# A change to a kernel

A Trainium2 kernel in raw Bass. Each change is traced through the code before it is run; then its result is given, and at the end why.

## The inputs

From the reference program:

~~~python
D_MODEL = 1024
BATCH = 1
SEQ = 512
DEPTH = 1
N_MIXERS = 2
N_ATTN_LAYERS = (DEPTH + N_MIXERS - 1) // N_MIXERS
N_FOURIER_LAYERS = DEPTH // N_MIXERS
N_DIFF_HEADS = 8
DIFF_HEAD_DIM = D_MODEL // N_DIFF_HEADS // 2
DIFF_V_DIM = 2 * DIFF_HEAD_DIM
Q_BLOCK = 128
N_FOURIER_GROUPS = 4
FOURIER_GROUP_DIM = D_MODEL // N_FOURIER_GROUPS
N_EXPERT_GROUPS = 4
EXPERTS_PER_GROUP = 4
N_EXPERTS = N_EXPERT_GROUPS * EXPERTS_PER_GROUP
EXPERT_TOP_K = 2
D_EXPERT = D_MODEL // 2
N_ADA = 6
ADA_INIT_SCALE = 0.5
EPS = 1e-6
DEPTH_2 = 2
N_ATTN_HEADS = 8
HEAD_DIM = D_MODEL // 16
ATTN_DIM = N_ATTN_HEADS * HEAD_DIM
FORGET_BIAS_MEAN = 3.0
POOL_WINDOWS = (2, 4, 8, 16)
N_POOL_GROUPS = len(POOL_WINDOWS)
POOL_GROUP_DIM = D_MODEL // 8
POOL_DIM = N_POOL_GROUPS * POOL_GROUP_DIM
EVEN_IN_DIM = 3 * ATTN_DIM + N_ATTN_HEADS + POOL_DIM
EVEN_MIX_DIM = ATTN_DIM + POOL_DIM
CONV_DIM = D_MODEL
CONV_WIDTH = 31
D_FF = 2816
FFN_CONV_WIDTH = 3
N_EVEN = (DEPTH_2 + 1) // 2
def setup_inputs(seed=0):
    out = dict(first_inputs(seed))
    for name, value in second_inputs(seed + 1).items():
        if name != "x":
            out[name + "_2"] = value
    return out
def setup_inputs(seed=0):
    import zlib
    import numpy as np
    out = dict(_drawn_inputs(seed))
    spreads = {}
    factors = {'norm_mix': 5.969,
     'norm_ffn': 4.306,
     'attn_lam_q1': 200.0,
     'attn_lam_k1': 53.16,
     'attn_lam_q2': 8.0,
     'attn_lam_k2': 8.0,
     'attn_subln': 6.316,
     'router_group_b': 8.0,
     'router_expert_b': 8.0,
     'even_q_norm_g_2': 6.118,
     'even_k_norm_g_2': 4.964,
     'odd_dw_b_2': 3.254,
     'odd_ln_b_2': 6.627,
     'ffn_conv_b_2': 3.172}
    for name, (base, spread) in spreads.items():
        noise = np.random.default_rng([zlib.crc32(name.encode()), seed]).standard_normal(out[name].shape)
        drawn = base * np.exp(spread * noise) if base else spread * noise
        out[name] = __import__('jax').numpy.asarray(drawn.astype(out[name].dtype))
    for name, factor in factors.items():
        out[name] = (out[name] * factor).astype(out[name].dtype)
    return out
~~~

## The kernel

This version passes the check below. Parts that the changes do not touch are left out, as marked.

~~~python
from contextlib import ExitStack
import concourse.bass as bass
from concourse import mybir
F32 = mybir.dt.float32
F32R = mybir.dt.float32r
I32 = mybir.dt.int32
U32 = mybir.dt.uint32
ALU = mybir.AluOpType
ACT = mybir.ActivationFunctionType
AX = mybir.AxisListType
P = 128
T = 512
NT = T // P
D = 1024
KC = D // P
H = 8
DH = 64
NE = 16
NG = 4
# ... lines 20 to 22 left out
FC = FF // P
WIN = (2, 4, 8, 16)
TAPS = 31
SLOTS = 4
AHEAD = 2
# ... lines 28 to 33 left out
POOL_TAPS = 10
# ... lines 35 to 40 left out
        self.at, self.n = {}, 0
# ... lines 42 to 47 left out
CONST = Cols([("ident", P), ("before", P), ("upto", P), ("dist", 2 * T - P), ("causal", P),
# ... lines 49 to 55 left out
class Stream:
    def __init__(self, sem, name, src, raw, hi, lo, continues=None, groups=0):
        self.src, self.raw, self.hi, self.lo, self.groups = src, raw, hi, lo, groups
# ... lines 59 to 66 left out
    def load(self, sp, i, c, src_i=None):
# ... lines 68 to 70 left out
        src = self.src[j:j + 1, s] if isinstance(j, int) else self.src[bass.ds(j, 1), s]
        sp.wait_ge(self.lo_done, i * SLOTS + (c + 1))
        sp.dma_start(self.raw[:, s, :], src).then_inc(self.loaded[s], 16)
    def split_hi(self, act, i, c):
# ... lines 75 to 78 left out
        act.activation(self.hi[:, s, :], self.raw[:, s, :], ACT.Copy).then_inc(self.hi_done, 1)
    def split_lo(self, dve, i, c):
        s = c % SLOTS
        i = i + self.groups
        dve.wait_ge(self.hi_done, i * SLOTS + (c + 1))
        dve.tensor_tensor(self.lo[:, s, :], self.raw[:, s, :], self.hi[:, s, :].bitcast(F32),
                          ALU.subtract).then_inc(self.lo_done, 1)
# ... lines 86 to 92 left out
def build(nc, a, out):
    ctx = ExitStack()
    with ctx:
        def sb(name, shape, dt=F32, stack=ctx):
            return stack.enter_context(nc.sbuf_tensor(name, shape, dt))
        def sem(name):
            return ctx.enter_context(nc.semaphore(name))
        const = sb("const", [P, CONST.n])
        param = sb("param", [P, PARAM.n])
        x = sb("x", [P, KC, T])
        h_hi = sb("h_hi", [P, KC, T], F32R)
        h_lo = sb("h_lo", [P, KC, T], F32R)
# ... lines 105 to 107 left out
        tmp = sb("tmp", [P, 4, T])
        ones = sb("ones", [P, P])
# ... lines 110 to 151 left out
        with ExitStack() as st:
            k2 = sb("k2", [P, KC, T], stack=st)
            with ExitStack() as st2:
                qk_sq = sb("qk_sq", [P, KC, T], stack=st2)
# ... lines 156 to 164 stand in the diff
            wf_lo = sb("wf_lo", [P, KC, H], F32R, stack=st)
            nck = sb("nck", [P, 2, T], stack=st)
            hd2_qk = sb("hd2_qk", [P, 2, 2, T], stack=st)
            hd2_v = sb("hd2_v", [P, 2, NT, P], stack=st)
            pt2 = sb("pt2", [P, 2, NT, P], stack=st)
            qk_r = sb("qk_r", [P, KC, NT, 2], stack=st)
            qk_std = sb("qk_std", [P, KC, NT, 2], stack=st)
            fl = sb("fl", [P, 5, NT * H], stack=st)
            cq = sb("cq", [P, NT, H], stack=st)
            gain_q = sb("gain_q", [P, 1], stack=st)
            fix16 = sb("fix16", [P, 2, 16], stack=st)
# ... lines 176 to 214 left out
        ps = ctx.enter_context(nc.psum_tensor("ps", [P, 8, T], F32))
        SSQ, RB = 7, 6
        def C(name, i=0, w=None):
            s = CONST[name]
            return const[:, s] if w is None else const[:, s.start + i:s.start + i + w]
        def PR(name, i=0, w=None):
            s = PARAM[name]
            return param[:, s] if w is None else param[:, s.start + i:s.start + i + w]
        def PR_at(name, i, per=1, off=0):
            s = PARAM[name]
            at = i * per + (s.start + off)
# ... lines 226 to 228 left out
        sb_ = Stream(sem, "b", a["w_b"], raw, w_hi, w_lo)
# ... lines 230 to 239 left out
        t_done, hhi_done, hlo_done = sems("t_done hhi_done hlo_done")
# ... lines 241 to 255 left out
        w2_in, q2_done, q2_sq, q2_ssq, q2_std, q2_r, q2_rrep, q2_rb, k2_done = sems(
            "w2_in q2_done q2_sq q2_ssq q2_std q2_r q2_rrep q2_rb k2_done")
        v2_done, u2_zero, u2_done, wf_hi_done, wf_done = sems("v2_done u2_zero u2_done wf_hi_done wf_done")
        f_mm, f_step, f_exp, f_cum, f_turned, c_rows_done = sems("f_mm f_step f_exp f_cum f_turned c_rows_done")
        win_step, win_done, mix_step, mixed_done, pool_mm = sems("win_step win_done mix_step mixed_done pool_mm")
        g_hd, g_ck, g_nck, g_s, g_free, g_nm, g_exp, g_r, g_p = sems(
            "g_hd g_ck g_nck g_s g_free g_nm g_exp g_r g_p")
# ... lines 263 to 270 left out
        def _(sp):
            sp.dma_start(const[:], a["const"]).then_inc(in_const, 16)
# ... lines 273 to 303 left out
        def _(act):
# ... lines 305 to 340 left out
            with act.Fori(0, 2 * H // SLOTS) as i:
                for c in range(SLOTS):
                    sa.split_hi(act, i, c + AHEAD)
                    sa.multiplied(act, i, c)
                    act.activation(qk[:, bass.ds(i * SLOTS + c, 1)], ps[:, c % 2:c % 2 + 1], ACT.Copy,
                                   scale=const[:, bass.ds(i * SLOTS + (c + CONST["qkscale"].start), 1)])\
# ... lines 347 to 355 left out
            def exps(i, t):
                for half in range(2):
                    act.wait_ge(nm_ready, i * 8 + (t + 1))
                    act.activation(at_p[:, t % 2 * 2 + half], at_p[:, t % 2 * 2 + half], ACT.Exp,
                                   bias=at_nm[:, t % 2, half:half + 1],
# ... lines 361 to 387 left out
            act.activation(o_std[:], o_ssq[:], ACT.Sqrt, bias=C("eps"), scale=1.0 / P).then_inc(o_std_done, 1)
            for k in range(KC):
                act.wait_ge(o_tr, k + 1)
                act.activation(h_hi[:, k], ps[:, k % 4], ACT.Copy, scale=subln[:, 0:1]).then_inc(hhi_done, 1)
# ... lines 392 to 400 left out
            act.activation(r44[:, 1], r44[:, 0], ACT.Exp).then_inc(route_exp, 1)
            act.wait_ge(route_sel, 2)
            act.activation(r4[:, 9], r4[:, 8], ACT.Exp).then_inc(route_exp, 1)
# ... lines 404 to 407 left out
            def expert_tokens_hi(n):
                act.wait_ge(e_turned, n + 2)
                act.activation(e_hi[:].rearrange("p (b k) c -> p b (k c)", b=2), ps[:, 0:2], ACT.Copy).then_inc(e_hi_done, 1)
# ... lines 411 to 414 left out
            def hidden_hi(n):
                act.wait_ge(hid_turned, n + 2)
                act.activation(hid_hi[:].rearrange("p f c -> p (f c)"), ps[:, 4], ACT.Copy).then_inc(hid_hi_done, 1)
            def evict_y(i, c, n):
                sm.multiplied(act, i, c)
                act.wait_ge(y_free, n + 1)
                act.activation(e_y[:].rearrange("p (b c) -> p b c", b=2), ps[:, 5:7], ACT.Copy).then_inc(y_evicted, 1)
# ... lines 422 to 458 left out
            act.activation(wf_hi[:], w_f[:], ACT.Copy).then_inc(wf_hi_done, 1)
            for c in range(AHEAD):
                sb_.split_hi(act, 0, c)
            hi_parts(2 * KC)
            with act.Fori(0, 2) as i:
                for c in range(SLOTS):
                    sb_.split_hi(act, i, c + AHEAD)
                    sb_.multiplied(act, i, c)
                    act.activation(k2[:, bass.ds(i * SLOTS + c, 1)], ps[:, c % 2:c % 2 + 1], ACT.Copy).then_inc(q2_done, 1)
                    act.wait_ge(q2_done, i * SLOTS + (2 + c + 1))
                    act.activation(qk_sq[:, bass.ds(i * SLOTS + c, 1)], k2[:, bass.ds(i * SLOTS + c, 1)], ACT.Square)\
                       .then_inc(q2_sq, 1)
            for c in range(SLOTS):
                sb_.split_hi(act, 2, c + AHEAD)
# ... lines 473 to 493 stand in the diff
                    act.wait_ge(g_free, guard)
                act.activation(nck[:, j], ps[:, 2 + j], ACT.Copy).then_inc(g_nck, 1)
            def g_exps(i, t):
                q = t % NT
                n = (q + 1) * P
                act.wait_ge(g_nm, i * 8 + (t + 1))
                act.activation(tmp[:, t % 4, 0:n], tmp[:, t % 4, 0:n], ACT.Exp, bias=at_nm[:, t % 2, 0:1],
                               accum_out=at_sum[:, t % 2, 0:1]).then_inc(g_exp, 1)
            def g_turned(i, t):
# ... lines 503 to 505 left out
                act.activation(pt2[:, t % 2, 0:q + 1].rearrange("p k c -> p (k c)"), ps[:, 4 + t % 2, 0:(q + 1) * P],
                               ACT.Copy).then_inc(g_pt, 1)
            def g_out_hi(i, t):
# ... lines 509 to 511 left out
                dst = h_hi[rows, i:i + 1, cols] if isinstance(i, int) else h_hi[rows, bass.ds(i, 1), cols]
                act.activation(dst, ps[rows, 6 + t % 2:7 + t % 2, 0:P], ACT.Copy).then_inc(g_hi, 1)
# ... lines 514 to 525 left out
            act.sem_inc(g_nck, 2)
            g_neg_c(0, 0, None)
            g_exps(0, 0)
            g_exps(0, 1)
            g_turned(0, 0)
# ... lines 531 to 536 stand in the diff
                hi_parts(t_at)
                with act.Fori(0, 2 * FC // SLOTS) as it:
                    for c in range(SLOTS):
                        p, val = c // 2, c % 2
                        sb_.split_hi(act, it + i0, c0 + c + AHEAD)
                        sb_.multiplied(act, it + i0, c0 + c)
                        act.wait_ge(glo_done, it * 2 + (f * FC + p + 1))
                        act.activation(tmp[:, c], ps[:, c], ACT.Identity,
                                       scale=PR_at("ffn_w", it, 6, 3 * p + (f * 2 + val) * 3 * FC + 2),
                                       bias=PR_at("ffn_b", it, 2, p + (f * 2 + val) * FC)).then_inc(tap0, 1)
                        if val:
                            act.wait_ge(conv_done, it * 4 + (f * 2 * FC + 4 + c))
                            act.activation(tmp[:, c - 1], tmp[:, c - 1], ACT.Silu).then_inc(silu2, 1)
                            act.wait_ge(gv_done, it * 2 + (f * FC + p + 1))
                            act.activation(gv_hi[:, bass.ds(it * 2 + p, 1)], tmp[:, c:c + 1], ACT.Copy).then_inc(ghi_done, 1)
                last = FC if f == 0 else FC - AHEAD
                i1, c1 = i0 + 2 * FC // SLOTS, c0
                with act.Fori(0, FC // SLOTS) as it:
                    for c in range(SLOTS):
                        sb_.split_hi(act, it + i1, c1 + c + AHEAD)
# ... lines 557 to 562 left out
            with act.Fori(0, KC // 2) as it:
                for c in range(SLOTS):
                    sb_.split_hi(act, it + 22, 2 + c + AHEAD)
                    if c % 2:
# ... lines 567 to 571 left out
                        for j in range(PE_TAPS):
                            act.activation(diag[:, p, j], C("ident"), ACT.Copy,
                                           scale=PR_at("dw_w", it, 2 * TAPS, p * TAPS + POOL_TAPS + j))\
                               .then_inc(diag_done, 1)
                        act.wait_ge(glu_done, it * 2 + (2 + p + 1))
                        for j in range(POOL_TAPS):
                            act.wait_ge(part_step, it * (2 * POOL_TAPS) + (p * POOL_TAPS + j + 1))
                            act.activation(prod[:, (p * POOL_TAPS + j) % 4], glu[:, p, j:j + T], ACT.Copy,
                                           scale=PR_at("dw_w", it, 2 * TAPS, p * TAPS + j)).then_inc(prod_done, 1)
            rms_squares(7, ready=0, src=conv, sem=centred)
            rms_std(7)
            for k in range(KC):
                act.wait_ge(t_done, 5 * KC + k + 1)
                act.activation(act_out[:, k], tmp[:, k % 4], ACT.Silu, bias=PR("ln_b", k, 1)).then_inc(ln_silu, 1)
                act.wait_ge(ln_silu, k + 1)
                act.activation(h_hi[:, k], act_out[:, k], ACT.Copy).then_inc(hhi_done, 1)
# ... lines 588 to 590 left out
        def _(pe):
# ... lines 592 to 606 left out
            def parts_made(k, at):
                pe.wait_ge(hlo_done, at + k + 1)
# ... lines 609 to 615 left out
            def product_t(dst, w, k, t, first, last):
                hi, lo = w
                tok = slice(t * P, (t + 1) * P)
                pe.matmul(dst, h_hi[:, k, tok], hi, start=first, stop=False, skip_group_check=True)
                pe.matmul(dst, h_lo[:, k, tok], hi, start=False, stop=False, skip_group_check=True)
                return pe.matmul(dst, h_hi[:, k, tok], lo, start=False, stop=last, skip_group_check=True)
# ... lines 622 to 656 left out
            pe.matmul(ps[:, RB, 0:2], ones[0:DH, :], lam_prod[0:DH, :], start=True, stop=True,
                      skip_group_check=True).then_inc(lam_mm, 1)
# ... lines 659 to 737 left out
            first = True
            for t in range(NT):
                for j in range(t + 1):
                    pe.matmul(ps[:, RB, t * NE:(t + 1) * NE], C("before") if j == t else ones[:], r16[:, 0, j],
                              start=first, stop=(j == t), skip_group_check=True)
                    first = False
# ... lines 744 to 769 left out
            def expert_down(i, c0, n):
                pe.wait_ge(hid_lo_done, n + 2)
                pe.wait_ge(y_evicted, n + 1)
                for f in range(FEC):
                    sm.ready(pe, i, c0 + f)
                    for half in range(2):
                        hi, lo = sm.parts(c0 + f, half, T)
                        dst = ps[:, 5 + half]
# ... lines 778 to 797 left out
            with pe.Fori(0, n_rounds) as r:
                with pe.Fori(0, NE // 2) as m:
                    for s in range(2):
                        pe.wait_ge(onehot_done, r * NE + m * 2 + (s + 1))
                        for t in range(NT):
                            last = pe.matmul(ps[:, SSQ, bass.ds(m * 8 + s * 4, 4)], onehot[:, s, t],
                                             tok_table[:, t, bass.ds(m * 2 + s, 1)], start=(t == 0), stop=(t == NT - 1),
                                             skip_group_check=True)
# ... lines 806 to 824 left out
            for k in range(KC):
                if k >= 4:
                    pe.wait_ge(x_new, KC + k - 3)
                for t in range(NT):
                    last = pe.transpose(ps[:, k % 4, t * P:(t + 1) * P], y_tok[:, 0, t, k * P:(k + 1) * P], C("ident"))
# ... lines 830 to 834 left out
            with pe.Fori(0, 2) as i:
# ... lines 836 to 843 left out
            for c in range(SLOTS):
                sb_.ready(pe, 2, c)
                for k in range(2):
                    for t in range(NT):
# ... lines 848 to 853 stand in the diff
                    pe.wait_ge(q2_done, 2 + KC)
                else:
                    pe.wait_ge(u2_done, c - 1)
# ... lines 857 to 900 stand in the diff
                pe.matmul(ps[:, 2 + bank], ones[0:H, :], rows, start=True, stop=True, skip_group_check=True)\
                  .then_inc(g_ck, 1)
            def g_scores(i, t):
                j, q = t % 8 // NT, t % NT
# ... lines 905 to 908 left out
                pe.matmul(ps[:, t % 2, 0:(q + 1) * P], hd2_qk[d, j, 0, q * P:(q + 1) * P],
                          hd2_qk[d, j, 1, 0:(q + 1) * P], start=True, stop=False, skip_group_check=True)
                pe.matmul(ps[:, t % 2, q * P:(q + 1) * P], C("ident"), C("causal"), start=False, stop=True,
                          skip_group_check=True).then_inc(g_s, 1)
            def g_turn(i, t):
                pe.wait_ge(g_p, i * 8 + (t + 1))
                pe.wait_ge(g_pt, i * 8 + (t + 1))
                for k in range(t % NT + 1):
                    last = pe.transpose(ps[:, 4 + t % 2, k * P:(k + 1) * P], tmp[:, t % 4, k * P:(k + 1) * P], C("ident"))
                last.then_inc(g_tr, 1)
            def g_values(i, t):
# ... lines 920 to 922 left out
                for k in range(q + 1):
                    last = pe.matmul(ps[:, 6 + t % 2, 0:P], hd2_v[:, j, k], pt2[:, t % 2, k], start=(k == 0),
                                     stop=(k == q), skip_group_check=True)
                last.then_inc(g_o, 1)
            def g_pe(i, more):
                for t in range(8):
# ... lines 929 to 932 left out
                    if more or t + 2 < 8:
                        g_scores(i, t + 2)
                    if more or t + 1 < 8:
                        g_turn(i, t + 1)
# ... lines 937 to 943 stand in the diff
            g_scores(0, 0)
            g_scores(0, 1)
            g_turn(0, 0)
            with pe.Fori(0, H // 2 - 1) as i:
                g_pe(i, True)
            g_pe(H // 2 - 1, False)
            def project(i, c0, x_at, norm, h_at=0):
                for m in range(KC):
                    sb_.ready(pe, i, c0 + m)
# ... lines 953 to 966 stand in the diff
                    for c in range(SLOTS):
                        sb_.ready(pe, it + i0, c0 + c)
                        pe.wait_ge(conv_done, it * 4 + (f * 2 * FC + c + 1))
                        for k in range(KC):
                            if c == 0:
                                parts_made(k, h_at)
# ... lines 973 to 977 left out
                def down(i, c, k, first, last_k):
                    sb_.ready(pe, i, c)
                    for m in LAST_FIRST:
                        last = product(ps[:, m], sb_.parts(c, m), None, first, last_k, gv_hi[:, k], gv_lo[:, k])
# ... lines 982 to 1027 left out
        def _(dve):
            def rms_spread(n, mean=False):
                if mean:
                    dve.wait_ge(sq_free, 4 + KC * (n + 1))
                    dve.tensor_scalar(rstd[:], ps[:, SSQ, 0:NT], 1.0 / D, None, ALU.mult).then_inc(rstd_done, 1)
                else:
                    dve.wait_ge(std_done, n + 1 - (n > MEAN))
                    dve.reciprocal(rstd[:], std[:]).then_inc(rstd_done, 1)
# ... lines 1036 to 1038 left out
            def normalise(h_at, gain, bias=None):
# ... lines 1040 to 1042 left out
                def lo(k):
                    dve.wait_ge(hhi_done, h_at + k + 1)
# ... lines 1045 to 1049 left out
                    ins.then_inc(hlo_done, 1)
# ... lines 1051 to 1056 left out
            dve.memset(ones[:], 1.0).then_inc(ones_done, 1)
# ... lines 1058 to 1190 left out
            def over(ap, axis, shape):
                return ap.unsqueeze(axis).broadcast_to(shape)
# ... lines 1193 to 1218 left out
            dve.tensor_tensor(r16[:, 0], r16[:, 1], r16[:, 2], ALU.add).then_inc(route_sel, 1)
# ... lines 1220 to 1241 left out
            dve.tensor_scalar(iota_r[:], C("iota"), 1.0, None, ALU.add).then_inc(iota_done, 1)
# ... lines 1243 to 1247 left out
            def hidden_lo(n):
                dve.wait_ge(hid_hi_done, n + 1)
                dve.tensor_tensor(hid_lo[:].rearrange("p f c -> p (f c)"), ps[:, 4],
                                  hid_hi[:].bitcast(F32).rearrange("p f c -> p (f c)"), ALU.subtract).then_inc(hid_lo_done, 1)
# ... lines 1252 to 1275 left out
            with dve.Fori(0, n_rounds) as r:
                with dve.Fori(0, NE // 2) as m:
                    for s in range(2):
                        dve.wait_ge(slots_done, r * NE + m * 2 + (s + 1))
                        dve.wait_ge(iota_done, r + 1)
                        dve.tensor_tensor(onehot[:, s], pos1[:, :, bass.ds(m * 2 + s, 1)].broadcast_to([P, NT, P]),
                                          over(iota_r[:], 1, [P, NT, P]), ALU.is_equal).then_inc(onehot_done, 1)
                dve.wait_ge(slots_done, r * NE + (NE + 2))
                dve.wait_ge(idx_ready, r * (2 * NE) + 1)
                dve.tensor_copy(slot_table[:].rearrange("p e f -> p (e f)"), ps[:, SSQ, 0:4 * NE]).then_inc(slot_idx, 1)
                dve.wait_ge(slot_idx, r * 4 + 1)
                dve.tensor_copy(slot_src[:], slot_table[:, :, 0]).then_inc(slot_idx, 1)
                dve.scalar_tensor_tensor(out=slot_dst_f[:], in0=slot_table[:, :, 3], scalar=-4096.0,
                                         in1=slot_table[:, :, 1], op0=ALU.mult, op1=ALU.add).then_inc(slot_idx, 1)
                dve.wait_ge(slot_idx, r * 4 + 3)
                dve.tensor_scalar(slot_dst[:], slot_dst_f[:], 4096.0, None, ALU.add).then_inc(slot_idx, 1)
                dve.tensor_scalar(iota_r[:], iota_r[:], float(P), None, ALU.add).then_inc(iota_done, 1)
# ... lines 1293 to 1305 left out
                for c in range(AHEAD, SLOTS):
                    sm.split_lo(dve, r * EXPERT_GROUPS + (EXPERT_GROUPS - 1), c)
            dve.wait_ge(y_loaded, 32)
            for t in range(NT):
                dve.tensor_tensor(y_tok[:, 0, t], y_tok[:, 0, t], y_tok[:, 1, t], ALU.add).then_inc(y_added, 1)
            for k in range(KC):
                dve.wait_ge(y_turned, k + 1)
                dve.scalar_tensor_tensor(out=x[:, k], in0=ps[:, k % 4], scalar=mod[:, 5 * KC + k:5 * KC + k + 1],
                                         in1=x[:, k], op0=ALU.mult, op1=ALU.add).then_inc(x_new, 1)
            rms_spread(2)
            dve.wait_ge(rb_done, 3)
            for k in range(KC):
                dve.scalar_tensor_tensor(out=x[:, k], in0=x[:, k], scalar=PR("norm_final", k, 1), in1=ps[:, RB],
# ... lines 1319 to 1322 left out
            dve.wait_ge(rb_done, 4)
            normalise(2 * KC, lambda k: PR("even_norm", k, 1))
            dve.wait_ge(wf_hi_done, 1)
            dve.tensor_tensor(wf_lo[:], w_f[:], wf_hi[:].bitcast(F32), ALU.subtract).then_inc(wf_done, 1)
# ... lines 1327 to 1335 stand in the diff
                              over(PR("b_f"), 1, [P, NT, H]), ALU.add).then_inc(mix_step, 1)
            dve.wait_ge(mix_step, 1)
            dve.scalar_tensor_tensor(out=fl[:, 1], in0=fl[:, 0], scalar=-1.0, in1=fl[:, 0], op0=ALU.mult, op1=ALU.max).then_inc(f_step, 1)
            dve.wait_ge(f_exp, 1)
            dve.tensor_scalar(fl[:, 2], fl[:, 2], 1.0, None, ALU.add).then_inc(f_step, 1)
# ... lines 1341 to 1383 stand in the diff
                dve.wait_ge(g_nck, i * 2 + (t // NT + 3))
                dve.wait_ge(g_s, i * 8 + (t + 1))
                dve.wait_ge(g_tr, i * 8 + (t + 1))
                dve.memset(carrier[:, t % 2:t % 2 + 1], 0.0)
                dve.tensor_tensor_reduce(out=tmp[:, t % 4, 0:n], in0=ps[:, t % 2, 0:n], in1=nck[:, j, 0:n], scale=1.0,
                                         scalar=-BIG, op0=ALU.add, op1=ALU.max, accum_out=at_m[:, t % 2, 0:1])\
# ... lines 1390 to 1392 left out
                flat = cq[:].rearrange("p t h -> p (t h)")
                c = flat[:, q * H + h:q * H + h + 1] if isinstance(i, int) else flat[:, bass.ds(h + q * H, 1)]
                dve.scalar_tensor_tensor(out=at_nm[:, t % 2, 0:1], in0=at_m[:, t % 2, 0:1], scalar=c, in1=c, op0=ALU.add,
                                         op1=ALU.subtract, reverse1=True).then_inc(g_nm, 1)
            def g_normed(i, t):
                n = (t % NT + 1) * P
                dve.wait_ge(g_exp, i * 8 + (t + 1))
                dve.reciprocal(at_r[:, t % 2, 0:1], at_sum[:, t % 2, 0:1]).then_inc(g_r, 1)
                dve.wait_ge(g_r, i * 8 + (t + 1))
                dve.tensor_scalar(tmp[:, t % 4, 0:n], tmp[:, t % 4, 0:n], at_r[:, t % 2, 0:1], None, ALU.mult)\
                   .then_inc(g_p, 1)
            def g_out_lo(i, t):
                j, q = t // NT, t % NT
                rows, cols = slice(j * DH, (j + 1) * DH), slice(q * P, (q + 1) * P)
                at = slice(i, i + 1) if isinstance(i, int) else bass.ds(i, 1)
                dve.wait_ge(g_hi, i * 8 + (t + 1))
                dve.tensor_tensor(h_lo[rows, at, cols], ps[rows, 6 + t % 2:7 + t % 2, 0:P], h_hi[rows, at, cols].bitcast(F32),
                                  ALU.subtract).then_inc(g_lo, 1)
# ... lines 1411 to 1418 left out
            dve.sem_inc(g_lo, 2)
            g_biased(0, 0)
            g_biased(0, 1)
            g_normed(0, 0)
# ... lines 1423 to 1428 stand in the diff
                    sb_.multiplied(dve, i, c0 + m)
                    dve.tensor_tensor(x[:, m], ps[:, m % 2], x[:, m], ALU.add).then_inc(x_new, 1)
            add_projected(4, 0)
            def ffn_dve(f, n, h_at, i0, c0):
                rms_spread(n)
                dve.wait_ge(rb_done, n + 1)
                normalise(h_at, lambda k: PR("ffn_norm", f * KC + k, 1))
                def lo_part(it, p):
                    dve.wait_ge(ghi_done, it * 2 + (f * FC + p + 1))
                    at = bass.ds(it * 2 + p, 1)
                    dve.tensor_tensor(gv_lo[:, at], tmp[:, 2 * p + 1:2 * p + 2], gv_hi[:, at].bitcast(F32), ALU.subtract)\
                       .then_inc(glo_done, 1)
                with dve.Fori(0, 2 * FC // SLOTS) as it:
                    for c in range(SLOTS):
                        p, val = c // 2, c % 2
                        sb_.split_lo(dve, it + i0, c0 + c + AHEAD)
                        dve.wait_ge(tap0, it * 4 + (f * 2 * FC + c + 1))
                        for tap in (1, 0):
# ... lines 1447 to 1449 left out
                            dve.scalar_tensor_tensor(
                                out=tmp[:, c, back:], in0=ps[:, c, 0:T - back],
                                scalar=PR_at("ffn_w", it, 6, 3 * p + (f * 2 + val) * 3 * FC + tap),
                                in1=tmp[:, c, back:], op0=ALU.mult, op1=ALU.add).then_inc(tap1 if tap else conv_done, 1)
                        if val:
                            dve.wait_ge(silu2, it * 2 + (f * FC + p + 1))
                            dve.wait_ge(conv_done, it * 4 + (f * 2 * FC + 4 + c + 1))
                            dve.tensor_tensor(tmp[:, c], tmp[:, c - 1], tmp[:, c], ALU.mult).then_inc(gv_done, 1)
# ... lines 1458 to 1464 left out
                for n, m in enumerate(LAST_FIRST):
# ... lines 1466 to 1469 left out
                    dve.tensor_tensor(x[:, m], ps[:, m], x[:, m], ALU.add).then_inc(x_new, 1)
# ... lines 1471 to 1479 left out
            def at(ap, q):
                return ap[:, q:q + 1] if isinstance(q, int) else ap[:, bass.ds(q, 1)]
            def merge(q, p, step):
# ... lines 1483 to 1485 left out
                else:
                    dve.wait_ge(merge_step, q * 2 + step)
# ... lines 1488 to 1491 left out
                dve.tensor_tensor(at(conv, q), at(conv, q), part_of, ALU.add)\
                   .then_inc(sq_done if step == 2 else merge_step, 1)
            def conv_pair(it, first):
                for c in range(SLOTS):
                    sb_.split_lo(dve, it + 22, 2 + c + AHEAD)
                    if c % 2:
# ... lines 1498 to 1504 left out
                        for n in range(DVE_TAPS):
                            j = POOL_TAPS + PE_TAPS + n
                            dst = odd[:, p:p + 1] if n % 2 else at(conv, q)
                            src = glu[:, p:p + 1, j:j + T]
# ... lines 1509 to 1528 left out
            for k in range(KC):
                dve.tensor_tensor(conv[:, k], conv[:, k], ps[:, RB], ALU.subtract).then_inc(centred, 1)
# ... lines 1531 to 1537 left out
            for k in range(KC):
                dve.wait_ge(hhi_done, 5 * KC + NG + k + 1)
                dve.tensor_tensor(h_lo[:, k], act_out[:, k], h_hi[:, k].bitcast(F32), ALU.subtract).then_inc(hlo_done, 1)
# ... lines 1541 to 1543 left out
        def _(pool):
# ... lines 1545 to 1595 left out
            with pool.Fori(0, n_rounds) as r:
# ... lines 1597 to 1599 left out
                with pool.Fori(0, NE - 2) as e:
                    gather(r, e + 2, r * (2 * NE) + e * 2 + 4)
                    scatter(r, e, r * (2 * NE) + e * 2 + 5)
                scatter(r, NE - 2, r * (2 * NE) + 2 * NE)
                scatter(r, NE - 1, r * (2 * NE) + (2 * NE + 1))
            pool.wait_ge(scattered, n_rounds * (16 * NE))
            pool.wait_ge(y_turned, KC)
# ... lines 1607 to 1628 stand in the diff
                    settle(j)
                one = (lambda ap, n: ap[:, n]) if isinstance(i, int) else (lambda ap, n: ap[:, bass.ds(n, 1)])
                pool.tensor_copy(hd2_qk[:, j, 0], one(k2, i)).then_inc(g_hd, 1)
                pool.tensor_copy(hd2_qk[:, j, 1], one(k2, i + KC // 2)).then_inc(g_hd, 1)
                pool.tensor_copy(hd2_v[:, j], v2[:, :, bass.ds(i * P, P)]).then_inc(g_hd, 1)
            pool.wait_ge(k2_done, KC)
# ... lines 1635 to 1640 stand in the diff
            pool.wait_ge(x_new, 5 * KC)
            settle(0)
            pool.memset(zero[:], 0.0).then_inc(part_zero, 1)
            pool.wait_ge(part_zero, 1)
            pool.sem_inc(part_done, 2)
            pool.sem_inc(part_step, 4)
            with pool.Fori(0, KC // 2) as it:
                for p in range(2):
                    for j in range(POOL_TAPS):
# ... lines 1650 to 1654 left out
                        pool.tensor_tensor(part[:, p], prod[:, base % 4], zero[:] if j == 0 else part[:, p], ALU.add)\
# ... lines 1656 to 1754 left out
~~~

## The check

Each version is built for the chip and then run in the instruction-level simulator with its race detector on. The run must end, and the outputs must be finite and agree with the reference within bounds. A version can fail by a data race, a semaphore race, a deadlock, NaN or inf, wrong values, a read of memory that it has not written, or a refusal by the build. The simulator fills memory that was never written with NaN and refuses most reads of bytes that still belong to an earlier tile.

## Change 1, to the kernel above

~~~diff
--- before.py
+++ after.py
@@ -156,9 +156,8 @@
             c_rows = sb("c_rows", [P, H, T], stack=st)
             v2 = sb("v2", [P, NT, T], stack=st)
             u2 = sb("u2", [P, NG, 16 + T], stack=st)
-            win = sb("win", [P, 2, 16 + T], stack=st)
+            win = sb("win", [P, NG, 16 + T], stack=st)
             win_tmp = sb("win_tmp", [P, 16 + T], stack=st)
-            mixed = sb("mixed", [P, 2, T], stack=st)
             w_pool = sb("w_pool", [P, NG, P], stack=st)
             w_f = sb("w_f", [P, KC, H], stack=st)
             wf_hi = sb("wf_hi", [P, KC, H], F32R, stack=st)
@@ -473,21 +472,18 @@
             sb_.multiplied(act, 2, SLOTS - 1)
             for t in range(NT):
                 act.activation(v2[:, t], ps[:, 2 + t], ACT.Copy).then_inc(v2_done, 1)
+            act.wait_ge(q2_ssq, 1)
+            act.activation(qk_std[:].rearrange("p k t j -> p (k t j)"), ps[:, SSQ, 0:KC * NT * 2], ACT.Sqrt,
+                           bias=C("eps")).then_inc(q2_std, 1)
+            act.wait_ge(f_step, 2)
+            act.activation(fl[:, 2], fl[:, 1], ACT.Exp, scale=-1.0).then_inc(f_exp, 1)
+            act.wait_ge(f_step, 3)
+            act.activation(fl[:, 3], fl[:, 2], ACT.Ln).then_inc(f_exp, 1)
             act.wait_ge(u2_zero, 1)
             for c in range(SLOTS):
                 sb_.split_hi(act, 3, c + AHEAD)
                 sb_.multiplied(act, 3, c)
                 act.activation(u2[:, c, 16:], ps[:, c % 2], ACT.Copy).then_inc(u2_done, 1)
-            act.wait_ge(f_step, 2)
-            act.activation(fl[:, 2], fl[:, 1], ACT.Exp, scale=-1.0).then_inc(f_exp, 1)
-            act.wait_ge(f_step, 3)
-            act.activation(fl[:, 3], fl[:, 2], ACT.Ln).then_inc(f_exp, 1)
-            act.wait_ge(q2_ssq, 1)
-            act.activation(qk_std[:].rearrange("p k t j -> p (k t j)"), ps[:, SSQ, 0:KC * NT * 2], ACT.Sqrt,
-                           bias=C("eps")).then_inc(q2_std, 1)
-            for c in range(NG):
-                act.wait_ge(pool_mm, c + 1)
-                act.activation(h_hi[:, NG + c], ps[:, 2 + c % 2], ACT.Copy, scale=PR("pool_scale", c, 1)).then_inc(hhi_done, 1)
             def g_neg_c(h, j, guard):
                 act.wait_ge(g_ck, h + 1)
                 if guard is not None:
@@ -531,6 +527,9 @@
             with act.Fori(0, H // 2 - 1) as i:
                 g_act(i, True)
             g_act(H // 2 - 1, False)
+            for c in range(NG):
+                act.wait_ge(pool_mm, c + 1)
+                act.activation(h_hi[:, NG + c], ps[:, 2 + c % 2], ACT.Copy, scale=PR("pool_scale", c, 1)).then_inc(hhi_done, 1)
             split_and_square(sb_, 4, 0, KC, 4, 3 * KC)
             def ffn_act(f, n, t_at, i0, c0):
                 rms_std(n)
@@ -848,6 +847,32 @@
                         last = product_t(ps[:, 2 + t], sb_.parts(c, k, T), 2 * c + k, t,
                                          c == 0 and k == 0, c == SLOTS - 1 and k == 1)
                 last.then_inc(sb_.used, 1)
+            for m in range(KC):
+                pe.wait_ge(q2_sq, m + 1)
+                for t in range(NT):
+                    at = (m * NT + t) * 2
+                    last = pe.matmul(ps[:, SSQ, at:at + 2], qk_sq[:, m, t * P:(t + 1) * P], C("half"), start=True,
+                                     stop=True, skip_group_check=True)
+            last.then_inc(q2_ssq, 1)
+            pe.wait_ge(wf_done, 1)
+            for t in range(NT):
+                for k in range(KC):
+                    last = product_t(ps[:, RB, t * H:(t + 1) * H], (wf_hi[:, k], wf_lo[:, k]), k, t, k == 0, k == KC - 1)
+            last.then_inc(f_mm, 1)
+            def running_sum():
+                pe.wait_ge(f_step, 4)
+                first = True
+                for t in range(NT):
+                    for j in range(t + 1):
+                        last = pe.matmul(ps[:, RB, (NT + t) * H:(NT + t + 1) * H], C("upto") if j == t else ones[:],
+                                         fl[:, 4, j * H:(j + 1) * H], start=first, stop=(j == t), skip_group_check=True)
+                        first = False
+                last.then_inc(f_cum, 1)
+            def turn_sum():
+                pe.wait_ge(f_step, 5)
+                for t in range(NT):
+                    last = pe.transpose(ps[0:H, RB, t * P:(t + 1) * P], cq[:, t], C("ident"))
+                last.then_inc(f_turned, 1)
             for c in range(SLOTS):
                 sb_.ready(pe, 3, c)
                 if c < 2:
@@ -857,44 +882,20 @@
                 for k in range(KC):
                     last = product(ps[:, c % 2], sb_.parts(c, k), k, k == 0, k == KC - 1)
                 last.then_inc(sb_.used, 1)
-            pe.wait_ge(wf_done, 1)
-            for t in range(NT):
-                for k in range(KC):
-                    last = product_t(ps[:, RB, t * H:(t + 1) * H], (wf_hi[:, k], wf_lo[:, k]), k, t, k == 0, k == KC - 1)
-            last.then_inc(f_mm, 1)
-            for m in range(KC):
-                pe.wait_ge(q2_sq, m + 1)
-                for t in range(NT):
-                    at = (m * NT + t) * 2
-                    last = pe.matmul(ps[:, SSQ, at:at + 2], qk_sq[:, m, t * P:(t + 1) * P], C("half"), start=True,
-                                     stop=True, skip_group_check=True)
-            last.then_inc(q2_ssq, 1)
-            pe.wait_ge(f_step, 4)
-            first = True
-            for t in range(NT):
-                for j in range(t + 1):
-                    last = pe.matmul(ps[:, RB, (NT + t) * H:(NT + t + 1) * H], C("upto") if j == t else ones[:],
-                                     fl[:, 4, j * H:(j + 1) * H], start=first, stop=(j == t), skip_group_check=True)
-                    first = False
-            last.then_inc(f_cum, 1)
-            pe.wait_ge(f_step, 5)
-            for t in range(NT):
-                last = pe.transpose(ps[0:H, RB, t * P:(t + 1) * P], cq[:, t], C("ident"))
-            last.then_inc(f_turned, 1)
-            for m in range(KC):
-                pe.wait_ge(q2_rrep, m + 1)
-                if m >= 2:
-                    pe.wait_ge(k2_done, m - 1)
-                for t in range(NT):
-                    last = pe.matmul(ps[:, m % 2, t * P:(t + 1) * P], tmp[:, 2 + m % 2, t * P:(t + 1) * P], C("ident"),
-                                     start=True, stop=True, skip_group_check=True)
-                last.then_inc(q2_rb, 1)
-            for g in range(NG):
-                pe.wait_ge(mixed_done, g + 1)
-                if g >= 2:
-                    pe.wait_ge(hlo_done, 3 * KC + g - 1)
-                pe.matmul(ps[:, 2 + g % 2], w_pool[:, g], mixed[:, g % 2], start=True, stop=True,
-                          skip_group_check=True).then_inc(pool_mm, 1)
+                if c == 0:
+                    running_sum()
+                if c == 1:
+                    turn_sum()
+                for m in (2 * c, 2 * c + 1):
+                    pe.wait_ge(q2_rrep, m + 1)
+                    if m >= 2:
+                        pe.wait_ge(k2_done, m - 1)
+                    else:
+                        pe.wait_ge(v2_done, NT)
+                    for t in range(NT):
+                        last = pe.matmul(ps[:, 4 + m % 2, t * P:(t + 1) * P], tmp[:, 2 + m % 2, t * P:(t + 1) * P],
+                                         C("ident"), start=True, stop=True, skip_group_check=True)
+                    last.then_inc(q2_rb, 1)
             def g_neg_c(h, bank):
                 pe.wait_ge(g_nck, h + 1)
                 rows = c_rows[0:H, h] if isinstance(h, int) else c_rows[0:H, bass.ds(h, 1)]
@@ -937,7 +938,7 @@
                     g_values(i, t)
             pe.sem_inc(g_tr, 4)
             pe.sem_inc(g_o, 2)
-            pe.wait_ge(hlo_done, 3 * KC + NG)
+            pe.wait_ge(u2_done, NG)
             pe.wait_ge(c_rows_done, 1)
             pe.wait_ge(k2_done, KC)
             g_neg_c(0, 0)
@@ -953,14 +954,20 @@
                     if m >= 2:
                         pe.wait_ge(x_new, x_at + m - 1)
                     for k in range(KC):
-                        if m == 0 and h_at:
+                        if m == 0 and h_at + k >= 3 * KC:
                             parts_made(k, h_at)
                         last = product(ps[:, m % 2], sb_.parts(c0 + m, k), k, k == 0, k == KC - 1)
                     last.then_inc(sb_.used, 1)
                     if m >= 2:
                         rms_sum(norm, m - 2)
             pe.wait_ge(g_lo, 2 + NT * H)
-            project(4, 0, 3 * KC, 4)
+            for g in range(NG):
+                pe.wait_ge(mixed_done, g + 1)
+                if g >= 2:
+                    pe.wait_ge(hlo_done, 3 * KC + g - 1)
+                pe.matmul(ps[:, 2 + g % 2], w_pool[:, g], win[:, g, 16:], start=True, stop=True,
+                          skip_group_check=True).then_inc(pool_mm, 1)
+            project(4, 0, 3 * KC, 4, 3 * KC - NG)
             def ffn_pe(f, n, h_at, i0, c0):
                 rms_sums(n, first=KC - 2)
                 with pe.Fori(0, 2 * FC // SLOTS) as it:
@@ -1327,9 +1334,12 @@
             dve.tensor_scalar(gain_q[:], PR("q_norm"), DH ** -0.5, None, ALU.mult).then_inc(f_step, 1)
             for c in range(AHEAD):
                 sb_.split_lo(dve, 0, c)
-            with dve.Fori(0, 4) as i:
+            with dve.Fori(0, 3) as i:
                 for c in range(SLOTS):
                     sb_.split_lo(dve, i, c + AHEAD)
+            dve.wait_ge(q2_std, 1)
+            dve.reciprocal(qk_r[:], qk_std[:]).then_inc(q2_r, 1)
+            dve.wait_ge(q2_r, 1)
             dve.wait_ge(f_mm, 1)
             dve.tensor_tensor(fl[:, 0].rearrange("p (t h) -> p t h", t=NT),
                               ps[:, RB, 0:NT * H].rearrange("p (t h) -> p t h", t=NT),
@@ -1341,43 +1351,29 @@
             dve.wait_ge(f_exp, 2)
             dve.scalar_tensor_tensor(out=fl[:, 4], in0=fl[:, 0], scalar=0.0, in1=fl[:, 3], op0=ALU.min,
                                      op1=ALU.subtract).then_inc(f_step, 1)
-            dve.wait_ge(f_cum, 1)
-            dve.tensor_copy(cq[:].rearrange("p t h -> p (t h)"), ps[:, RB, NT * H:2 * NT * H]).then_inc(f_step, 1)
-            dve.wait_ge(q2_std, 1)
-            dve.reciprocal(qk_r[:], qk_std[:]).then_inc(q2_r, 1)
-            dve.wait_ge(q2_r, 1)
             def qk_spread(m):
                 dve.tensor_copy(tmp[:, 2 + m % 2].rearrange("p (t j c) -> p (t j) c", t=NT, j=2),
                                 over(qk_r[:, m].rearrange("p t j -> p (t j)"), 2, [P, 2 * NT, DH])).then_inc(q2_rrep, 1)
-            dve.wait_ge(f_turned, 1)
-            dve.scalar_tensor_tensor(out=c_rows[0:H], in0=over(ps[0:H, RB], 1, [H, H, T]), scalar=-1.0,
-                                     in1=over(const[0:H, CONST["ident"].start:CONST["ident"].start + H], 2, [H, H, T]),
-                                     op0=ALU.mult, op1=ALU.mult).then_inc(c_rows_done, 1)
             qk_spread(0)
             for m in range(KC):
+                if m % 2 == 0:
+                    sb_.split_lo(dve, 3, m // 2 + AHEAD)
+                if m == 2:
+                    dve.wait_ge(f_cum, 1)
+                    dve.tensor_copy(cq[:].rearrange("p t h -> p (t h)"), ps[:, RB, NT * H:2 * NT * H]).then_inc(f_step, 1)
+                if m == 4:
+                    dve.wait_ge(f_turned, 1)
+                    dve.scalar_tensor_tensor(out=c_rows[0:H], in0=over(ps[0:H, RB], 1, [H, H, T]), scalar=-1.0,
+                                             in1=over(const[0:H, CONST["ident"].start:CONST["ident"].start + H], 2, [H, H, T]),
+                                             op0=ALU.mult, op1=ALU.mult).then_inc(c_rows_done, 1)
                 if m >= 1:
                     dve.wait_ge(q2_rb, m)
                 if m + 1 < KC:
                     qk_spread(m + 1)
                 dve.wait_ge(q2_rb, m + 1)
                 gain = gain_q[:, 0:1] if m < KC // 2 else PR("k_norm")
-                dve.scalar_tensor_tensor(out=k2[:, m], in0=k2[:, m], scalar=gain, in1=ps[:, m % 2], op0=ALU.mult,
+                dve.scalar_tensor_tensor(out=k2[:, m], in0=k2[:, m], scalar=gain, in1=ps[:, 4 + m % 2], op0=ALU.mult,
                                          op1=ALU.mult).then_inc(k2_done, 1)
-            for g in range(NG):
-                dve.wait_ge(win_done, g + 1)
-                w = win[:, g % 2]
-                if g >= 2:
-                    dve.wait_ge(pool_mm, g - 1)
-                dve.scalar_tensor_tensor(out=mixed[:, g % 2, 16:], in0=w[:, 32:], scalar=1.0 / WIN[g],
-                                         in1=u2[:, g, 32:], op0=ALU.mult, op1=ALU.subtract).then_inc(mix_step, 1)
-                dve.tensor_tensor(fix16[:, g % 2], w[:, 16:32], C("invcount", 16 * g, 16), ALU.mult).then_inc(mix_step, 1)
-                dve.wait_ge(mix_step, 2 * g + 3)
-                dve.tensor_tensor(mixed[:, g % 2, 0:16], fix16[:, g % 2], u2[:, g, 16:32], ALU.subtract).then_inc(mixed_done, 1)
-            for g in range(NG):
-                dve.wait_ge(hhi_done, 3 * KC + g + 1)
-                dve.scalar_tensor_tensor(out=h_lo[:, NG + g], in0=ps[:, 2 + g % 2], scalar=PR("pool_scale", g, 1),
-                                         in1=h_hi[:, NG + g].bitcast(F32), op0=ALU.mult, op1=ALU.subtract)\
-                   .then_inc(hlo_done, 1)
             def g_biased(i, t):
                 j, q = t % 8 // NT, t % NT
                 n = (q + 1) * P
@@ -1423,6 +1419,21 @@
             with dve.Fori(0, H // 2 - 1) as i:
                 g_dve(i, True)
             g_dve(H // 2 - 1, False)
+            for g in range(NG):
+                dve.wait_ge(win_done, g + 1)
+                w = win[:, g]
+                dve.tensor_tensor(fix16[:, g % 2], w[:, 16:32], C("invcount", 16 * g, 16), ALU.mult).then_inc(mix_step, 1)
+                dve.scalar_tensor_tensor(out=w[:, 32:], in0=w[:, 32:], scalar=1.0 / WIN[g],
+                                         in1=u2[:, g, 32:], op0=ALU.mult, op1=ALU.subtract).then_inc(mix_step, 1)
+                dve.wait_ge(mix_step, 2 * g + 3)
+                dve.tensor_tensor(w[:, 16:32], fix16[:, g % 2], u2[:, g, 16:32], ALU.subtract).then_inc(mixed_done, 1)
+                if g:
+                    dve.wait_ge(mixed_done, g)
+            for g in range(NG):
+                dve.wait_ge(hhi_done, 3 * KC + g + 1)
+                dve.scalar_tensor_tensor(out=h_lo[:, NG + g], in0=ps[:, 2 + g % 2], scalar=PR("pool_scale", g, 1),
+                                         in1=h_hi[:, NG + g].bitcast(F32), op0=ALU.mult, op1=ALU.subtract)\
+                   .then_inc(hlo_done, 1)
             def add_projected(i, c0):
                 for m in range(KC):
                     sb_.split_lo(dve, i, c0 + m + AHEAD)
@@ -1607,22 +1618,6 @@
             settle(0)
             pool.memset(u2[:, :, 0:16], 0.0).then_inc(u2_zero, 1)
             pool.wait_ge(u2_zero, 1)
-            step = 0
-            for g in range(NG):
-                pool.wait_ge(u2_done, g + 1)
-                src, w = u2[:, g], 1
-                for d in range(g + 1):
-                    dst = win[:, g % 2] if (g - d) % 2 == 0 else win_tmp[:]
-                    if d == 0 and g >= 1:
-                        pool.wait_ge(win_done, g)
-                    if d == 0 and g >= 2:
-                        pool.wait_ge(mixed_done, g - 1)
-                    pool.tensor_tensor(dst[:, 2 * w - 1:], src[:, 2 * w - 1:], src[:, w - 1:16 + T - w], ALU.add)\
-                        .then_inc(win_step if d < g else win_done, 1)
-                    if d < g:
-                        step += 1
-                        pool.wait_ge(win_step, step)
-                    src, w = dst, 2 * w
             def g_stage(i, j, wait=True):
                 if wait:
                     pool.wait_ge(g_o, i * 8 + (2 + 4 * (j - 1)))
@@ -1635,6 +1630,20 @@
             pool.wait_ge(v2_done, NT)
             g_stage(0, 0, wait=False)
             g_stage(0, 1, wait=False)
+            step = 0
+            for g in range(NG):
+                pool.wait_ge(u2_done, g + 1)
+                src, w = u2[:, g], 1
+                for d in range(g + 1):
+                    dst = win[:, g] if (g - d) % 2 == 0 else win_tmp[:]
+                    if d == 0 and g >= 1:
+                        pool.wait_ge(win_done, g)
+                    pool.tensor_tensor(dst[:, 2 * w - 1:], src[:, 2 * w - 1:], src[:, w - 1:16 + T - w], ALU.add)\
+                        .then_inc(win_step if d < g else win_done, 1)
+                    if d < g:
+                        step += 1
+                        pool.wait_ge(win_step, step)
+                    src, w = dst, 2 * w
             with pool.Fori(1, H // 2) as i:
                 g_stage(i, 0)
                 g_stage(i, 1)
~~~

### Trace

1. Hunks in order.
- Allocation: `win` goes from 2 to 4 slots of 16+T, and `mixed` is removed.
- ACT: the `qk_std` Sqrt and the gate Exp and Ln move ahead of the four `u2` evictions. The four `pool_scale` evictions (banks 2, 3; `hhi_done`) move behind attention.
- PE: bank 7 square sums and bank 6 gate products move ahead of stream group 3. `running_sum`, `turn_sum` and the broadcast matmuls are woven into its c loop, with broadcasts now in banks 4, 5. The pool matmuls move behind the `g_lo` wait. The wait before attention becomes `u2_done, NG`. `project` gets `h_at` 3*KC-NG = 20.
- DVE: `Fori(0, 3)` replaces 4, and the last four `split_lo` calls, the `cq` copy and `c_rows` sit inside the m loop. Mixing is done in place in `win`, after attention.
- Pool: the window sums move behind `g_stage(0, *)` and write `win[:, g]`.

2. Space and layout. `win` grows by 2*528*4 = 4224 bytes and `mixed` frees 2*512*4 = 4096, so the net is +128 bytes per partition, and the tiles of this stack from `w_pool` on shift by 128. The full total is not printed. `c_rows` (16 KiB) follows `qk_sq` (16 KiB), whose stack has closed, so they can share bytes. The `c_rows` write waits on `f_turned`, which PE issues after all `qk_sq` matmuls. The Trainium skill (TensorE: Matmul & The Clock Gate) states that MATMULs complete in program order, so those reads have ended.

3. Is every stream chunk split exactly once? DVE splits 0 and 1, then i=0..2 gives 2 to 13. In the m loop, m=0,2,4,6 call `split_lo(dve, 3, m // 2 + AHEAD)` with 2,3,4,5, which are chunks 14 to 17. ACT splits the same 14 to 17 at c=0..3. `add_projected(4, 0)` continues at chunk 18. The sequence is complete.

4. Can the new weave deadlock? ACT waits `q2_ssq, 1`: PE reaches it after group 2, and `q2_sq` is 8 after ACT's two-trip loop. ACT waits `f_step, 2`: `gain_q` gave 1, and DVE gives 2 after `f_mm`, which PE issues before group 3. DVE first waits `q2_std`, which ACT gives before its `f_step` waits. The later steps give `f_step` 3 and 4 with `f_exp` 1 and 2.
- PE c=0: chunk 12 is already split. `running_sum` needs `f_step` 4. m=0 needs `q2_rrep` 1, issued before the DVE loop. m=1 needs 2, given in DVE m=0 after chunk 14, whose hi part ACT makes before `multiplied(act, 3, 0)`.
- PE c=1: `turn_sum` needs `f_step` 5. DVE m=2 gives it after chunk 15 and `f_cum`. ACT splits chunk 15 after evicting c=0, whose product was issued earlier. PE m=2 needs `q2_rrep` 3 (DVE m=1), and m=3 needs 4 (DVE m=2).
- PE c=2: chunk 14 and `u2_done` 1 are available. m=4 needs 5 (DVE m=3). m=5 needs 6 (DVE m=4), behind chunk 16 and `f_turned`, which c=1 already gave.
- PE c=3: chunk 15 is ready and `u2_done` 2 follows c=1. m=7 needs `q2_rrep` 8 from DVE m=6, behind chunk 17. ACT makes that chunk after `multiplied(act, 3, 2)`, and PE has issued that product. No cycle appears.

The SP body is left out. The old ACT already needed chunks 16 and 17 before its moved Sqrt, so the moved work adds no load that only later work could release.

5. PSUM banks in the weave. v2 used banks 2 to 5, and PE waits `v2_done, NT` before m=0 and m=1 write banks 4 and 5. m=2 waits `k2_done` 1, freeing bank 4, and m=3 waits 2, freeing bank 5. Bank 6: `f_step` 4 follows DVE's read of the gate products, `f_step` 5 follows the `cq` copy, and attention waits `c_rows_done`. Products alternate banks 0 and 1: c=0,1 wait `q2_done, 2 + KC`, and c=2,3 wait `u2_done` 1 and 2. The many `start=True` matmuls in bank 7 clear flags only, and none of those pairs accumulates afterwards.

6. Spread buffer `tmp[:, 2 + m % 2]`. DVE waits `q2_rb, m` before writing spread m+1 over slot m-1; for m=1 that is `q2_rb` 1, the end of PE's read of slot 2. `qk_r` is covered by `q2_r, 1`. For `gain_q`, ACT's `f_exp` follows `f_step` 2, which cannot be reached without `gain_q`'s increment.

7. Which waits vanish with the removed blocks? The `hlo_done, 3 * KC + NG` wait guarded banks 2, 3 and, indirectly, 0, 1. Now `u2_done, NG` covers 0, 1; `v2_done` covers 2, 3; `k2_done, KC` covers 4, 5; and bank 7's Sqrt read precedes `q2_std`, hence `k2_done`. `h_hi` rows 0 to 3 are overwritten after a `g_o` that PE gives behind every group-3 and gate product, and `h_lo` follows `g_hi`.

8. Pool sums. All four slots are distinct, so dropping the wait on `mixed_done` leaves no reuse. g=3 runs win_tmp, win, win_tmp, win from columns 1, 3, 7, 15; each source begins exactly at the column read, and DVE reads from 16. `win_tmp` is reused only after `win_done, g`. `win_step` orders stages inside a group. The sums need only `u2_done`, so Pool reaches staging for i=1 without depending on later attention.

9. In-place mixing. `fix16` reads w 16:32 and the scaled subtract writes 32: only, so they are disjoint. Does `mix_step, 2 * g + 3` cover both? One earlier increment plus two per group gives 3, 5, 7, 9: exactly both. Only then is 16:32 overwritten and `mixed_done` raised, so PE's read of `win[:, g, 16:]` follows all 512 columns. The subtract's input and output are the identical pattern. `fix16` slot 0 is reused at g=2, after g=1 waited `mixed_done, 1`; slot 1 is reused at g=3, after 2.

10. Pool matmuls behind attention. `g_lo` 2+32 = 34 is DVE's last. DVE had waited `g_nck` up to 3*2+1+3 = 10, which is 2+8, so every ACT read of banks 2 and 3 has ended. g=2 waits `hlo_done` 25, and that follows `hhi_done` 25, so both readers of bank 2 have left. DVE finishes all mixing before waiting for `hhi_done`, ACT reaches these evictions after `g_act`, and no ring forms. The operands remain fp32 SBUF with 512 output columns, one bank.

11. `project(4, 0, 3 * KC, 4, 3 * KC - NG)`: `20 + k >= 24` holds for k=4..7 and waits `hlo_done` 25..28, the pool parts in order. k=0..3 are covered by `g_lo`. Later `hhi_done` and `hlo_done` totals are unchanged. Tiles that later reuse `win` or `u2` have owners partly left out; printed compute writers come behind products that follow these waits.

12. Nothing found fails. The riskiest new access is PE reading `win[:, g, 16:]` after the in-place mix; `pe.wait_ge(mixed_done, g + 1)` closes it. The riskiest order is the PE/DVE/ACT weave, which resolves on every trip. The forecast is a pass, with residual risk in the left-out SP waits and the unseen space total.

Verdict before the run: it passes the check (chance of passing: 87 in 100).

### Result

The version passed the check.

## Why change 1 passed

A near version failed with a data race:

~~~text
PsumBankConflict: PSUM bank conflict (core 0): PE WRITE(ps) and the earlier Activation READ(ps) both use PSUM bank 1, partitions 0-31, and nothing orders them: the earlier instruction is Activation instruction #559 and engine PE is only synchronized with Activation instructions through #558.
Prior Instruction I-1322 : ACT Activation wait:S[b_used]>=20 out=[dt.float32@u2_set+1600:[[2112, 128], [1, 512]]] in=[dt.float32@ps_set+512:[[4096, 128], [1, 512]], 0, 1, 0] func=ActivationFunctionType.Copy  update:S[u2_done]++1
[cut]
~~~

From that version to this one:

~~~diff
--- before.py
+++ after.py
@@ -939,4 +939,5 @@
             pe.sem_inc(g_tr, 4)
             pe.sem_inc(g_o, 2)
+            pe.wait_ge(u2_done, NG)
             pe.wait_ge(c_rows_done, 1)
             pe.wait_ge(k2_done, KC)
~~~

The change takes `pe.wait_ge(hlo_done, 3 * KC + NG)` away from the start of attention. That wait had covered banks 0 and 1 indirectly. `hlo_done` followed `hhi_done` from the pool evictions, which stood behind all `u2` evictions on ACT. Those evictions now run after attention, so `pe.wait_ge(u2_done, NG)` takes over.

The near version lacks only that line. Its message names ACT's Copy from `ps_set+512` (bank 1) into `u2_set+1600`. Since 3*528+16 = 1600, this is the c=3 eviction of `ps[:, c % 2]`. The conflicting PE write is likely that of `g_scores(0, 1)` into `ps[:, t % 2]`.

The other waits miss this read. PE's last `u2_done` wait in the loop is 2. `k2_done, KC` reaches back through DVE's split of chunk 17 to ACT's `split_hi` of it. That split stands before the c=3 eviction and is likely the #558 through which PE is synchronized. The c=2 read of bank 0 precedes it, which fits a report for bank 1.

The deciding rule comes from the message: two engines on one bank and partitions need an order. The Trainium skill (PSUM — Partial Sum Buffer) states the same by bank and quadrant. The changed kernel on a chip: not run.

The trace in hindsight. The forecast was right. Step 7 decided it: it listed what the removed `hlo_done` wait had guarded and closed banks 0 and 1 with "`u2_done, NG` covers 0, 1". It did not say that `k2_done, KC` still orders bank 0 and leaves bank 1 open. Step 12 ranked the in-place mix as the riskiest access, while the near run shows the bank 1 handover failing once its wait is missing.

Step 4 rested on the left-out SP body for the loads, step 2 on an unprinted space total, and step 11 on partly left-out later tiles. The pass settles these doubts for the build and the simulator.

To carry over. When a block is moved past a phase and its semaphore wait goes with it, list every PSUM bank that wait covered indirectly, and check that a remaining wait reaches the last reader of each bank, not just the one before it.
